# A change to a kernel

A Trainium2 kernel in Tile. Each change is traced through the code before it is run; then its result is given, and at the end why.

## The inputs

From the reference program:

~~~python
D_MODEL = 1024
BATCH = 1
SEQ = 256
DEPTH = 4
GRID_W = 64
CTX_LEN = 256
N_MIXERS = 3
N_GDN_LAYERS = (DEPTH + 2) // 3
N_LRU_LAYERS = (DEPTH + 1) // 3
N_HG_LAYERS = DEPTH // 3
EPS = 1e-6
CONV_W = 4
CONV_PAD = (2, 1)
FFN_HIDDEN = -(-(8 * D_MODEL) // (3 * 256)) * 256
GDN_HEADS = 8
GDN_DK = 128
GDN_DV = 128
GDN_CHUNK = 64
GDN_QKV = GDN_HEADS * (2 * GDN_DK + GDN_DV)
GDN_Z = GDN_HEADS * GDN_DV
GDN_IN = GDN_QKV + GDN_Z + 4 * GDN_HEADS
LRU_WIDTH = D_MODEL
LRU_BLOCKS = 8
LRU_BW = LRU_WIDTH // LRU_BLOCKS
LRU_C = 8.0
HG_HEADS = 8
HG_DK = 128
HG_DV = D_MODEL // HG_HEADS
HG_CHUNK = 64
HG_QK = HG_HEADS * HG_DK
HG_V = HG_HEADS * HG_DV
HG_IN = 3 * HG_QK + 2 * HG_V
kernel_name = 'hybrid_gdn_rglru_hgrn2_flow_block'
~~~

The reference program's inputs, by name, type and shape:

~~~text
x: float32 [1, 256, 1024]
c: float32 [1, 1024]
ctx: float32 [1, 256, 1024]
c_ctx: float32 [1024]
ada_w: float32 [4, 1024, 6144]
ada_b: float32 [4, 6144]
norm_mix: float32 [4, 1024]
norm_ffn: float32 [4, 1024]
norm_final: float32 [1024]
ffn_w1: float32 [4, 1024, 2816]
ffn_w3: float32 [4, 1024, 2816]
ffn_w2: float32 [4, 2816, 1024]
gdn_w_in: float32 [2, 1024, 4128]
gdn_conv: float32 [2, 4, 3072]
gdn_a_log: float32 [2, 2, 8]
gdn_dt_bias: float32 [2, 2, 8]
gdn_norm: float32 [2, 128]
gdn_w_out: float32 [2, 1024, 1024]
lru_w_in: float32 [1, 1024, 2048]
lru_conv_w: float32 [1, 4, 1024]
lru_conv_b: float32 [1, 1024]
lru_w_r: float32 [1, 2, 8, 128, 128]
lru_b_r: float32 [1, 2, 1024]
lru_w_i: float32 [1, 2, 8, 128, 128]
lru_b_i: float32 [1, 2, 1024]
lru_lambda: float32 [1, 2, 1024]
lru_w_out: float32 [1, 1024, 1024]
hg_w_in: float32 [1, 1024, 5120]
hg_lb_logits: float32 [4, 1024]
hg_norm: float32 [1, 128]
hg_w_out: float32 [1, 1024, 1024]
~~~

## The kernel

This version passes the check below. Parts that the changes do not touch are left out, as marked.

~~~python
import numpy as np
import concourse.bass as bass
from concourse import mybir
from concourse.masks import make_identity
F32 = mybir.dt.float32
F32R = mybir.dt.float32r
BF16 = mybir.dt.bfloat16
U32 = mybir.dt.uint32
AF = mybir.ActivationFunctionType
ALU = mybir.AluOpType
PSUM = bass.MemoryType.PSUM
DRAM = bass.MemoryType.DRAM
P = 128
KT = 8
T = 512
TC = 256
DEPTH = 4
NH = 8
HB = 22
EPS = 1e-6
GRID_W = 64
ROWS = 4
GROUPS = ((0, 8), (8, 8), (16, 6))
LRU_GROUPS = ((0, 1), (2, 3), (4, 5), (6, 7))
PRM = {}
# ... lines 26 to 38 left out
NP_ = _layout()
class Net:
    def __init__(self, tc, I, out, layers=(0, 1, 2, 3), dump=None):
        self.tc, self.nc, self.I, self.out = tc, tc.nc, I, out
        self.layers, self.dump = layers, dump
        self.serial, self.ph = 0, "c"
    def nm(self, s):
        self.serial += 1
        return f"{self.ph}_{s}_{self.serial}"
    AHEAD, AHEAD_RAW = 2, 4
# ... lines 49 to 71 left out
    def load(self, src, w, pool=None):
        t = (pool or self.p_raw).tile([P, 1024], F32, tag="raw", name=self.nm("raw"))
        self.nc.sync.dma_start(t[:, :w], src)
        return t
    def load2(self, src):
        t = (self.p_ada or self.p_raw).tile([P, 2, T], F32, tag="raw", name=self.nm("raw"))
        self.nc.sync.dma_start(t, src)
        return t
    def take(self, *key, ahead=None):
        assert self.wplan[self.wpos][0] == key[0] and self.wplan[self.wpos][1] == key[1:], (key, self.wplan[self.wpos])
        self.wpos += 1
        self.fetch(self.AHEAD if ahead is None else ahead)
        return self.wready.pop(0)
    def fetch(self, ahead=AHEAD):
        nc = self.nc
        n = len(self.wplan)
        while self.wsplit_at < min(n, self.wpos + ahead):
            while self.wload_at < min(n, self.wsplit_at + 1):
                self.wload()
            t, w = self.wraw.pop(0)
            hi = self.p_w.tile([P, 1024], F32R, tag="whi", name=self.nm("whi"))
            lo = self.p_w.tile([P, 1024], F32R, tag="wlo", name=self.nm("wlo"))
            if self.hi_dve:
                nc.vector.tensor_copy(hi[:, :w], t[:, :w])
            else:
                nc.scalar.activation(hi[:, :w], t[:, :w], AF.Copy)
            nc.vector.tensor_tensor(out=lo[:, :w], in0=t[:, :w], in1=hi[:, :w].bitcast(F32), op=ALU.subtract)
            self.wready.append((hi, lo))
            self.wsplit_at += 1
        while self.wload_at < min(n, self.wpos + self.AHEAD_RAW):
            self.wload()
    def wload(self):
        name, idx, w = self.wplan[self.wload_at]
        if name == "w2":
            i, m, k0 = idx
            src = self.I[name][i, m, :, k0 * P : k0 * P + w]
        else:
            src = self.I[name]
            for x in idx:
                src = src[x]
        self.wraw.append((self.load(src, w), w))
        self.wload_at += 1
    def prm(self, name, a=0, b=None):
        at, w = PRM[name]
        return self.prm_t[:, at + a : at + (w if b is None else b)]
    def split(self, hi, lo, src):
        nc = self.nc
        nc.scalar.activation(hi, src, AF.Copy)
        nc.vector.tensor_tensor(out=lo, in0=src, in1=hi.bitcast(F32), op=ALU.subtract)
    def ps(self, tag):
        pool = {"d": self.p_d, "m": self.p_m, "o": self.p_o}[tag]
        return pool.tile([P, T], F32, tag=tag, name=self.nm("ps" + tag))
    def bank(self):
        self.nbank += 1
        return self.ps("ddmmmm"[self.nbank % 6])
# ... lines 127 to 139 left out
    def dense2(self, k1, k2, hs, ps1, ps2):
        w1, w2 = self.take(*k1), self.take(*k2, ahead=1)
        for s in range(2):
            for w, ps in ((w1, ps1), (w2, ps2)):
                self.dense(w, hs, s * TC, (s + 1) * TC, ps)
        return ps1, ps2
    def gather(self, po):
        first = []
        def add(out, lhsT, rhs, stop):
            ins = self.nc.tensor.matmul(out, lhsT, rhs, start=not first, stop=stop, skip_group_check=True)
            if first:
                self.behind(ins, first[0])
            else:
                first.append(ins)
            return ins
        return add
    def tr(self, out, in_):
        k = in_.shape[0]
        self.nc.tensor.transpose(out, in_, self.ident[:k, :k])
    def sigmoid(self, out, in_):
        nc = self.nc
        nc.scalar.activation(out, in_, AF.Exp, scale=-1.0)
        nc.scalar.activation(out, out, AF.Ln, bias=1.0)
        nc.scalar.activation(out, out, AF.Exp, scale=-1.0)
    def consts(self, pool):
        nc = self.nc
        self.prm_t = pool.tile([P, NP_], F32, name="prm")
        nc.sync.dma_start(self.prm_t, self.I["prm"])
        self.sc = pool.tile([P, KT, 32], F32, name="silu_c")
        nc.vector.memset(self.sc, 0.0)
        self.log_exp()
        sg = pool.tile([P, 16], F32, name="sig_c")
# ... lines 172 to 175 left out
        self.pick = pool.tile([P, 2, 32], F32, name="pick")
# ... lines 177 to 179 left out
        self.ident = pool.tile([P, P], F32, name="ident")
        make_identity(nc, self.ident)
        self.ones = pool.tile([P, P], F32, name="ones")
        nc.vector.memset(self.ones, 1.0)
        self.eps = pool.tile([P, 1], F32, name="eps")
        nc.vector.memset(self.eps, EPS)
        self.qeps = pool.tile([P, 1], F32, name="qeps")
        nc.vector.memset(self.qeps, P * EPS * EPS)
        self.tri = []
        for d in range(2):
            self.tri.append(pool.tile([P, P], F32, name=f"tri{d}"))
            self.causal(self.tri[d], self.ones, d, P)
    def causal(self, out, in_, d, n, chunks=1, fill=0.0):
        s = 1 if d == 0 else -1
        pattern = [[s, n]] if chunks == 1 else [[0, chunks], [s, n]]
        self.nc.gpsimd.affine_select(out=out, in_=in_, pattern=pattern, compare_op=ALU.is_ge, fill=fill, base=0, channel_multiplier=-s)
    def ada(self, i, summed):
        nc = self.nc
        mod = self.p_mod.tile([P, 48, 2], F32, tag="mod", name=f"mod{i}")
        self.mod[i] = mod
        for g in range(3):
            ps = self.ps("o")
            load = lambda kt, a: self.load(self.I["ada"][i, kt * P : (kt + 1) * P, g * 2048 + a * 1024 : g * 2048 + (a + 1) * 1024], 1024, self.p_ada)
            if summed:
                acc = [[self.p_ada.tile([P, 1024], F32, tag=f"acc{a}{s}", bufs=1, name=self.nm("acc")) for s in range(2)] for a in range(2)]
                for a in range(2):
                    for kt in range(KT):
                        w = load(kt, a)
                        for s in range(2):
                            o, c = acc[a][s], self.sc[:, kt, s : s + 1]
                            if kt == 0:
                                ins = nc.vector.tensor_scalar_mul(o, w, c)
# ... lines 212 to 216 left out
                for s in range(2):
                    for j in range(4):
                        nc.tensor.matmul(ps[32 * j : 32 * j + 32, :], self.pick[:, s, :], acc[j // 2][s][:, (j % 2) * T : (j % 2 + 1) * T],
                                         start=(s == 0), stop=(s == 1), tile_position=(0, 32 * j), skip_group_check=True)
                self.ada_out(i, g, ps, range(4))
# ... lines 222 to 233 left out
    def ada_out(self, i, g, ps, js):
        nc = self.nc
        sb = self.p_mod.tile([P, T], F32, tag="adasb", bufs=2, name=self.nm("adasb"))
        tp = self.ps("o")
        if len(js) == 4:
            nc.scalar.copy(sb, ps)
        else:
            nc.gpsimd.memset(sb, 0.0)
            for j in js:
                nc.scalar.copy(sb[32 * j : 32 * j + 32, :], ps[32 * j : 32 * j + 32, :])
        for q in range(4):
            self.tr(tp[:, q * P : (q + 1) * P], sb[:, q * P : (q + 1) * P])
        step = js[1] - js[0]
        pick = slice(js[0], js[-1] + 1, step)
        nc.vector.tensor_tensor(
            out=self.mod[i][:, g * 16 : (g + 1) * 16, :].rearrange("p (j q) s -> p q j s", q=4)[:, :, pick],
            in0=tp.rearrange("p (q j r) -> p q j r", q=4, j=4)[:, :, pick, 0:2],
            in1=self.prm(f"ada{i}", g * 16, (g + 1) * 16).rearrange("p (j q) -> p q j", q=4)[:, :, pick].unsqueeze(3).to_broadcast([P, 4, len(js), 2]),
            op=ALU.add)
    def step_ada(self, n=1):
        for _ in range(min(n, self.ada_left)):
            next(self.ada_gen)
            self.ada_left -= 1
    def start_ada(self, i, summed):
        self.ada_gen, self.ada_left = self.ada(i, summed), 51 if summed else 54
    def stats_begin(self, pool, ahead_x=3):
        self.ahead_x = ahead_x
        self.np_ = pool
        self.acc = [pool.tile([P, TC], F32, name=self.nm("acc")) for _ in range(2)]
        self.sq = [None, None]
    def stats_add(self, n, s):
        nc = self.nc
        x = self.x[n][:, s * TC : (s + 1) * TC]
        if n == 0:
            nc.scalar.activation(self.acc[s], x, AF.Square)
            return
        sq = self.np_.tile([P, TC], F32, tag="sq", bufs=4, name=self.nm("sq"))
        nc.scalar.activation(sq, x, AF.Square)
        if n < KT - 1:
            nc.vector.tensor_tensor(out=self.acc[s], in0=self.acc[s], in1=sq, op=ALU.add)
        else:
            self.sq[s] = sq
    def rstd(self, s):
        nc = self.nc
        ps = self.ps("m")
        nc.tensor.matmul(ps[:, :TC], self.ones, self.acc[s], start=True, stop=False)
        nc.tensor.matmul(ps[:, :TC], self.ones, self.sq[s], start=False, stop=True)
        r = self.np_.tile([P, TC], F32, tag=f"r{s}", bufs=1, name=self.nm("r"))
        nc.scalar.activation(r, ps[:, :TC], AF.Ln, bias=self.eps, scale=1.0 / 1024)
        nc.scalar.activation(r, r, AF.Exp, scale=-0.5)
        return r
    def behind(self, ins, first):
        self.tc.add_manual_dep(ins.ins, first.ins.name, mybir.DependencyInfo(mybir.DependencyClass.NoSync, mybir.DependencyReason.DATA), reason="order")
    def log_exp(self, last=None):
        ins = self.nc.scalar.preload_act_table_set("natural_log_exp_and_others")
        self.tc.keep_in_program_order(ins)
        if last is not None:
            self.behind(ins, last)
    def norm_mod(self, i, which, s, perm, ks=range(KT), r=None):
# ... lines 293 to 296 left out
        A = pool.tile([P, KT], F32, name=self.nm("A"))
        a, b = ks[0], ks[-1] + 1
        nc.vector.scalar_tensor_tensor(out=A[:, a:b], in0=mod[:, m0 + 8 + a : m0 + 8 + b, s], scalar=1.0, in1=self.prm(f"{which}{i}", a, b), op0=ALU.add, op1=ALU.mult)
        if r is None:
            r = self.rstd(s)
        tok = slice(s * TC, (s + 1) * TC)
        p = s == 1 and perm
        view = (lambda t: t.rearrange("p (r c) -> p r c", r=ROWS)) if p else (lambda t: t)
        dst = (lambda t: t.rearrange("p (c r) -> p r c", r=ROWS)) if p else (lambda t: t)
        for k in ks:
            hi, lo = self.h[k]
            bias, scale = mod[:, m0 + k, s : s + 1], A[:, k : k + 1]
            xr = pool.tile([P, TC], F32, tag="xr", bufs=self.ahead_x, name=self.nm("xr"))
            (nc.gpsimd if k % 2 else nc.vector).tensor_tensor(out=xr, in0=self.x[k][:, tok], in1=r, op=ALU.mult)
            hf = pool.tile([P, TC], F32, tag="hf", bufs=3, name=self.nm("hf"))
            if k % 3 == 1:
                nc.vector.tensor_scalar(out=hf, in0=xr, scalar1=scale, scalar2=bias, op0=ALU.mult, op1=ALU.add)
            else:
                nc.scalar.activation(hf, xr, AF.Identity, bias=bias, scale=scale)
            nc.scalar.activation(dst(hi[:, tok]), view(hf), AF.Copy)
            nc.vector.tensor_tensor(out=dst(lo[:, tok]), in0=view(hf), in1=dst(hi[:, tok].bitcast(F32)), op=ALU.subtract)
    def resid(self, ps, i, m, n, ss, perm=False, stats=False):
        nc = self.nc
        for s in ss:
            a, b = s * TC, (s + 1) * TC
            o, src = self.x[n][:, a:b], ps[:, a:b]
            if s == 1 and perm:
                o = o.rearrange("p (r c) -> p r c", r=ROWS)
                src = src.rearrange("p (c r) -> p r c", r=ROWS)
            self.mark = nc.vector.scalar_tensor_tensor(out=o, in0=src, scalar=self.mod[i][:, m * 8 + n, s : s + 1], in1=o, op0=ALU.mult, op1=ALU.add)
            if stats:
                self.stats_add(n, s)
# ... lines 329 to 344 left out
    def out_proj(self, wname, j, i, hs, ctx, perm):
        self.ph = f"L{i}op"
        self.nbank = 4
        with self.tc.tile_pool(name=self.nm("norm"), bufs=1) as pool:
            self.stats_begin(pool)
            self.last_blocks(lambda n: (wname, j, n), hs, ctx,
                             lambda ps, n, ss: self.resid(ps, i, 2, n, ss, perm, True),
                             lambda s: self.norm_mod(i, "nffn", s, False))
    def ffn(self, i, ctx, after):
# ... lines 354 to 356 left out
        with self.tc.tile_pool(name=self.nm("ada"), bufs=2) as self.p_ada, self.tc.tile_pool(name=self.nm("ffn"), bufs=1) as pool:
# ... lines 358 to 360 left out
            def some_ada(slabs):
                due[0] += slabs * steps
                while due[0] >= 1:
                    due[0] -= 1
                    self.step_ada()
            def up(g):
                k0, n = GROUPS[g]
                for hb in range(k0, k0 + n):
# ... lines 369 to 374 left out
                    s = pool.tile([P, T], F32, tag="s1", bufs=2, name=self.nm("s1"))
                    self.silu_ins = nc.scalar.activation(s[:, t0:T], p1[:, t0:T], AF.Silu)
                    gf = pool.tile([P, T], F32, tag="gf", bufs=2, name=self.nm("gf"))
                    self.mark = nc.vector.tensor_tensor(out=gf[:, t0:T], in0=s[:, t0:T], in1=p3[:, t0:T], op=ALU.mult)
                    hi = pool.tile([P, T], F32R, tag="ghi", bufs=14, name=self.nm("ghi"))
                    lo = pool.tile([P, T], F32R, tag="glo", bufs=14, name=self.nm("glo"))
# ... lines 381 to 384 left out
            def down(g):
                k0, n = GROUPS[g]
                hs = [gs[k0 + b] for b in range(n)]
                ss = (0, 1) if ctx else (1,)
                if g == 2:
                    self.ph = f"L{i}d"
                    self.last_blocks(lambda m: ("w2", i, m, k0), hs, ctx, lambda ps, m, ss: self.resid(ps, i, 5, m, ss, False, True), after)
                    return
                for m in range(KT):
                    ps = self.dense(self.take("w2", i, m, k0), hs, t0, T, self.bank())
                    self.resid(ps, i, 5, m, ss)
                    some_ada(1)
            up(0)
            down(0)
            up(1)
            down(1)
            up(2)
            self.step_ada(100)
            self.p_ada = None
            self.log_exp(self.silu_ins)
            with self.tc.tile_pool(name=self.nm("norm"), bufs=1) as npool:
                self.stats_begin(npool)
                down(2)
    def conv(self, ps, acc, taps, bias=None, s0=0):
        nc = self.nc
        t0 = s0 * TC
        nc.scalar.activation(acc[:, t0:], ps[:, t0:], AF.Identity, scale=taps[2], bias=0.0 if bias is None else bias)
        a = acc.rearrange("p (s l) -> p s l", l=TC)[:, s0:]
        x = ps.rearrange("p (s l) -> p s l", l=TC)[:, s0:]
        for j in (1, 0, 3):
            d = j - 2
            lo, hi = max(0, -d), TC - max(0, d)
            nc.vector.scalar_tensor_tensor(out=a[:, :, lo:hi], in0=x[:, :, lo + d : hi + d], scalar=taps[j], in1=a[:, :, lo:hi], op0=ALU.mult, op1=ALU.add)
    def gdn(self, i, j, ctx, perm):
        nc, tc = self.nc, self.tc
        t0 = 0 if ctx else TC
        c0 = 0 if ctx else 2
        s0 = 0 if ctx else 1
        def proj(nb, a=0):
            ps = self.dense(self.take("w_gin", j, nb, ahead=0), self.h, a, T)
            due[0] += 1.5 if nb < 16 else 2
            while due[0] >= 1:
                due[0] -= 1
                self.step_ada()
            return ps
        due = [0.0]
        def taps(nb):
            at = PRM[f"conv{j}"][0]
            return [self.prm_t[:, at + 24 * tap + nb : at + 24 * tap + nb + 1] for tap in range(4)]
        def silu(p, x, a, tag="e"):
            e = p.tile([P, T], F32, tag=tag, bufs=2, name=self.nm("e"))
            self.sigmoid(e[:, a:], x[:, a:])
            nc.gpsimd.tensor_tensor(out=x[:, a:], in0=x[:, a:], in1=e[:, a:], op=ALU.mult)
            return e
        dr = {k: self.p_dram.tile(list(s), F32, tag=k, name=f"{k}{i}") for k, s in
              (("gd", (16, T)), ("pd", (16, P, T)), ("qd", (NH, P, T)), ("zd", (NH, P, T)), ("xd", (KT, P, T)))}
        if i == 0:
            dr["xd"] = [self.I["xin"][:, k, :] for k in range(KT)]
        else:
            for k in range(KT):
                nc.sync.dma_start(dr["xd"][k], self.x[k])
        vtok = self.x
        with tc.tile_pool(name=self.nm("gdn"), bufs=1) as gp:
            kT = [gp.tile([P, T], F32, name=self.nm("kT")) for _ in range(NH)]
            UN = [[gp.tile([P, 16, P], F32, tag=f"UN{grp}{d}", name=self.nm("UN")) for d in range(2)] for grp in range(2)]
            small = lambda n: gp.tile([P, 4, 16], F32, name=self.nm(n))
            g, beta, gc, egl, negegc, wk, gcb = (small(n) for n in ("g", "beta", "gc", "egl", "negegc", "wk", "gcb"))
            lnk, nk = (gp.tile([P, 4, NH], F32, name=self.nm(n)) for n in ("lnk", "nk"))
            self.ph = f"L{i}ab"
            with tc.tile_pool(name=self.nm("ab"), bufs=1) as p:
                tiny = lambda n: p.tile([P, 4, 16], F32, name=self.nm(n))
                wab, wk0 = self.take("w_gab", j), self.take("w_gin", j, 8, ahead=1)
                ps, k0 = self.ps("d"), self.ps("d")
                wq0 = self.take("w_gin", j, 0, ahead=1) if i == 0 else None
                q0 = self.ps("m") if wq0 else None
                first = [(n, bank, w, self.gather(bank)) for n, bank, w in ((64, ps, wab), (P, k0, wk0), (P, q0, wq0)) if w]
                for a, b, ks in ((0, TC, range(4)), (TC, T, range(4)), (0, T, range(4, 8))) if i == 0 else ((0, TC, range(8)), (TC, T, range(8))):
                    for n, bank, w, add in first:
                        for kt in ks:
                            wh, wl = (t[:, n * kt : n * kt + n] for t in w)
                            hh, hl = (t[:, a:b] for t in self.h[kt])
                            for m, (x, y) in enumerate(((wh, hh), (wl, hh), (wh, hl))):
                                ins = add(bank[:n, a:b], x, y, (b, kt, m) == (T, 7, 2))
                                if bank is q0 and a == 0 and kt == 0 and m == 0:
                                    self.behind(ins, self.ada_pe)
                ab = p.tile([64, T], F32, name=self.nm("ab"))
                nc.scalar.copy(ab, ps[0:64, :])
                tp = self.ps("m")
                for c in range(4):
                    self.tr(tp[:, c * 64 : (c + 1) * 64], ab[:, c * P : (c + 1) * P])
                tv = tp[:, :256].rearrange("p (c k) -> p c k", k=64)
                bc = lambda ap: ap.unsqueeze(1).to_broadcast([P, 4, 16])
                x, e, u, ln = tiny("x"), tiny("e"), tiny("u"), tiny("ln")
                nc.vector.tensor_tensor(out=x, in0=tv[:, :, 0:16], in1=bc(self.prm(f"dtb{j}")), op=ALU.add)
                nc.scalar.activation(beta, tv[:, :, 32:48], AF.Exp, scale=-1.0)
                nc.scalar.activation(gcb, beta, AF.Ln, bias=1.0)
                nc.scalar.activation(beta, gcb, AF.Exp, scale=-1.0)
                nc.scalar.activation(e, x, AF.Abs)
                nc.scalar.activation(e, e, AF.Exp, scale=-1.0)
                nc.vector.tensor_scalar_add(u, e, 1.0)
                nc.scalar.activation(ln, u, AF.Ln)
                nc.vector.scalar_tensor_tensor(out=u, in0=u, scalar=1.0, in1=e, op0=ALU.subtract, op1=ALU.subtract)
                nc.vector.tensor_tensor(out=ln, in0=ln, in1=u, op=ALU.subtract)
                nc.vector.scalar_tensor_tensor(out=x, in0=x, scalar=0.0, in1=ln, op0=ALU.max, op1=ALU.add)
                ea = p.tile([P, 16], F32, name=self.nm("ea"))
                nc.scalar.activation(ea, self.prm(f"alog{j}"), AF.Exp)
                nc.vector.scalar_tensor_tensor(out=g, in0=x, scalar=-1.0, in1=bc(ea), op0=ALU.mult, op1=ALU.mult)
                tp = self.ps("m")
                cv = tp[:, 0:64].rearrange("p (d c h) -> p d c h", d=2, c=4)
                for d in range(2):
                    nc.tensor.matmul(cv[:, d], self.tri[d], g[:, :, 8 * d : 8 * d + 8], start=True, stop=True)
                tl = self.ps("m")
                nc.tensor.matmul(tl[:, 0:64], self.ones, g.rearrange("p c k -> p (c k)"), start=True, stop=True)
                nc.vector.tensor_copy(gc.rearrange("p c (d h) -> p d c h", d=2), cv)
                nc.vector.tensor_tensor(out=gcb, in0=gcb, in1=gc, op=ALU.add)
                tg = self.ps("m")
                gT = p.tile([16, T], F32, name=self.nm("gT"))
                for c in range(4):
                    self.tr(tg[0:16, c * P : (c + 1) * P], gc[:, c, :])
                nc.vector.tensor_copy(gT, tg[0:16, :])
                nc.sync.dma_start(dr["gd"], gT)
                lv = tl[:, 0:64].rearrange("p (c k) -> p c k", c=4)
                nc.vector.tensor_tensor(out=x, in0=lv, in1=gc, op=ALU.subtract)
                nc.scalar.activation(egl, lv, AF.Exp)
                nc.scalar.activation(x, x, AF.Exp)
                nc.scalar.activation(e, gc, AF.Exp)
                nc.vector.tensor_scalar_mul(negegc, e, -1.0)
                nc.vector.tensor_tensor(out=wk, in0=beta, in1=x, op=ALU.mult)
            def gbc(pool, col, tag, bufs, a=0):
                t = pool.tile([P, T], F32, tag=tag, bufs=bufs, name=self.nm("gb"))
                nc.sync.dma_start(t[:, a:], dr["gd"][col : col + 1, a:].to_broadcast([P, T - a]))
                return t
            def head_kq(p, h):
                gbs = [gbc(p, 8 * d + h, f"gb{d}", 2) for d in range(2)]
                v = lambda t: t.rearrange("p (c k) -> p c k", k=P)
                self.ph = f"L{i}kq"
                ps = k0 if h == 0 else proj(8 + h)
                self.conv(ps, kT[h], taps(8 + h))
                self.fetch()
                e = silu(p, kT[h], 0)
                nc.scalar.activation(e, kT[h], AF.Square)
                yield
                self.ph = f"L{i}kq"
                ps = q0 if h == 0 and q0 else proj(h, t0)
                q = p.tile([P, T], F32, tag="q", bufs=2, name=self.nm("q"))
                self.conv(ps, q, taps(h), s0=s0)
                self.fetch()
                silu(p, q, t0, "z")
                nc.sync.dma_start(dr["qd"][h][:, t0:], q[:, t0:])
                yield
                self.ph = f"L{i}kq"
                ss = self.ps("o")
                for c in range(4):
                    nc.tensor.matmul(ss[:, c : c + 1], e[:, c * P : (c + 1) * P], self.ones[:, 0:1], start=True, stop=True)
                nc.scalar.activation(lnk[:, :, h], ss[:, 0:4], AF.Ln, bias=self.eps)
                gk = p.tile([P, 2, 4], F32, tag="gk", bufs=2, name=self.nm("gk"))
                nc.vector.tensor_tensor(out=gk, in0=gcb.rearrange("p c (d h) -> p h d c", d=2)[:, h], in1=lnk[:, :, h].unsqueeze(1).to_broadcast([P, 2, 4]), op=ALU.add)
                yield
                self.ph = f"L{i}kq"
                kk, kq = self.ps("m"), self.ps("m")
                for c in range(4):
                    sl = slice(c * P, (c + 1) * P)
                    nc.tensor.matmul(kk[:, sl], kT[h][:, sl], kT[h][:, sl], start=True, stop=True)
                for c in range(c0, 4):
                    sl = slice(c * P, (c + 1) * P)
                    nc.tensor.matmul(kq[:, sl], kT[h][:, sl], q[:, sl], start=True, stop=True)
                for d in range(2):
                    E = gbs[d]
                    (nc.vector, nc.gpsimd)[d].tensor_tensor(out=v(E), in0=v(E), in1=gk[:, d].unsqueeze(2).to_broadcast([P, 4, P]), op=ALU.subtract)
                    self.causal(v(E), v(E), d, P, 4, -1e30)
                    nc.scalar.activation(E, E, AF.Exp)
                for d in range(2):
                    E = gbs[d]
                    pt = p.tile([P, T], F32, tag=f"pt{d}", bufs=2, name=self.nm("pt"))
                    nc.vector.tensor_tensor(out=UN[h // 4][d][:, 4 * (h % 4) : 4 * (h % 4) + 4, :], in0=v(kk), in1=v(E), op=ALU.mult)
                    nc.vector.tensor_tensor(out=pt[:, t0:], in0=kq[:, t0:], in1=E[:, t0:], op=ALU.mult)
                    nc.sync.dma_start(dr["pd"][8 * d + h][:, t0:], pt[:, t0:])
                yield
            def key_lengths():
                self.ph = f"L{i}kq"
                nc.scalar.activation(nk, lnk, AF.Exp, scale=0.5)
                nc.scalar.activation(lnk, lnk, AF.Exp, scale=-1.0)
                nc.vector.tensor_tensor(out=wk.rearrange("p c (d h) -> p c d h", d=2), in0=wk.rearrange("p c (d h) -> p c d h", d=2),
                                        in1=lnk.unsqueeze(2).to_broadcast([P, 4, 2, 8]), op=ALU.mult)
            def head_v(p, h):
                self.ph = f"L{i}v"
                nb = 16 + h
                ps = proj(nb)
                acc = p.tile([P, T], F32, tag="acc", bufs=2, name=self.nm("vacc"))
                self.conv(ps, acc, taps(nb))
                self.fetch()
                silu(p, acc, 0)
                tp = self.ps("m")
                for c in range(4):
                    self.tr(tp[:, c * P : (c + 1) * P], acc[:, c * P : (c + 1) * P])
                nc.scalar.copy(vtok[h], tp)
                v = vtok[h].rearrange("p (c k) -> p c k", k=P)
                nc.gpsimd.tensor_tensor(out=v, in0=v, in1=nk[:, :, h : h + 1].to_broadcast([P, 4, P]), op=ALU.mult)
            def head_z(p, h):
                self.ph = f"L{i}z"
                ps = proj(24 + h, t0)
                z = p.tile([P, T], F32, tag="e", bufs=2, name=self.nm("z"))
                self.sigmoid(z[:, t0:], ps[:, t0:])
                nc.vector.tensor_tensor(out=z[:, t0:], in0=z[:, t0:], in1=ps[:, t0:], op=ALU.mult)
                self.fetch()
                nc.sync.dma_start(dr["zd"][h][:, t0:], z[:, t0:])
            with tc.tile_pool(name=self.nm("inv"), bufs=1) as ip, tc.tile_pool(name=self.nm("work"), bufs=1) as p:
                invs = [self.inverse(ip, UN[n], f"L{i}i", self.x[6:8]) for n in range(2)]
                def solve(n, last=1):
                    for inv in invs[: last + 1]:
                        while n and next(inv, None) is not None:
                            n -= 1
                before = iter(())
                left = 17
                for h in range(NH):
                    head = head_kq(p, h)
                    for st in range(2):
                        next(head)
                        next(before, None)
                        if (h, st) >= (4, 1):
                            n = min(left, 2 if st == 0 else 1)
                            left -= n
                            solve(n, 0)
                    before = head
                for _ in before:
                    pass
                key_lengths()
                one = {"v": head_v, "z": head_z}
                fill = self.gdn_fill()
                for f, h in fill[0]:
                    solve(4)
                    one[f](p, h)
                solve(1000, 0)
                def out_split(heads):
                    for h in heads:
                        self.split(hs[h][0][:, t0:], hs[h][1][:, t0:], kT[h][:, t0:])
                products = sum(len(f) for f in fill[1:])
                done = []
                for pr in range(4):
                    ch = self.chain(p, dr, gbc, (2 * pr, 2 * pr + 1), kT, vtok, UN, egl, negegc, wk, c0, t0, f"L{i}ch", j)
                    todo = list(fill[1 + pr])
                    for _ in ch:
# ... lines 627 to 634 left out
                    if pr == 1:
                        solve(1000)
                        o = [gp.tile([P, 4, T], F32R, tag=f"UN0{d}", name=self.nm("o")) for d in range(2)]
# ... lines 638 to 643 left out
    def gdn_fill(self):
        return (
            (("v", 0), ("v", 1), ("v", 2), ("z", 0)),
            (("v", 3), ("z", 1)),
            (("v", 4), ("v", 5), ("z", 2), ("z", 3)),
            (("v", 6), ("v", 7), ("z", 4), ("z", 5)),
            (("z", 6), ("z", 7)),
        )
    def inverse(self, ip, UN, ph, spare):
        nc = self.nc
        B = [slice(32 * b, 32 * b + 32) for b in range(4)]
        flat = lambda t: t.rearrange("p a b -> p (a b)")
        def t4(tag, shape=(32, 32)):
            self.ph = ph
            return ip.tile([P, *shape], F32, tag=tag, name=self.nm("i" + tag))
        nd, nd2 = t4("c"), t4("X", (16, 32))
        for b in range(4):
            nc.scalar.copy(nd2[B[b]], UN[1][B[b], :, B[b]])
            nc.scalar.copy(nd[B[b], :, 0:16].rearrange("p i u -> p u i"), UN[0][B[b], :, B[b]])
            yield 1
        nc.vector.transpose(nd[:, :, 16:32].rearrange("p j u -> p u j"), flat(nd2))
        L = t4("b")
        nc.vector.transpose(flat(L), flat(nd))
        W = t4("a")
        nc.gpsimd.memset(W, 0.0)
        nc.gpsimd.memset(flat(W)[:, 0 : 1024 : 33], 1.0)
        yield 1
        tmp = t4("tmp", (256, 1)).rearrange("p a b -> p (a b)")
        for k in range(31):
            r, c = 31 - k, k + 1
            tv = tmp[:, : r * c].rearrange("p (r c) -> p r c", c=c)
            nc.vector.tensor_tensor(out=tv, in0=L[:, k + 1 : 32, k : k + 1].to_broadcast([P, r, c]),
                                    in1=W[:, k : k + 1, 0:c].to_broadcast([P, r, c]), op=ALU.mult)
            nc.vector.tensor_tensor(out=W[:, k + 1 : 32, 0:c], in0=W[:, k + 1 : 32, 0:c], in1=tv, op=ALU.subtract)
            if k % 3 == 2:
                yield 1
# ... lines 680 to 682 left out
        U = [keep[:, :, 0:16], swap[:, :, 16:32]]
        Tr = [swap[:, :, 0:16], keep[:, :, 16:32]]
        yield 1
        for d in range(2):
            for b in range(4):
                nc.scalar.copy(UN[d][B[b], :, B[b]], U[d][B[b]].rearrange("p i u -> p u i"))
            yield 1
        pairs = (((0, 1), (2, 3)), ((1, 0), (3, 2)))
        T64 = [t.rearrange("p (n k) -> p n k", k=64) for t in spare]
        for t in spare:
            nc.gpsimd.memset(t, 0.0)
        mm = nc.tensor.matmul
        x32 = self.ps("m")
# ... lines 696 to 704 left out
        X = t4("X", (16, 32))
        nc.scalar.activation(flat(X), x32, AF.Copy, scale=-1.0)
        yield 1
        u32, tt = self.ps("m"), self.ps("m")
# ... lines 709 to 718 left out
        for d in range(2):
            for a, b in pairs[d]:
                nc.scalar.copy(UN[d][B[a], :, B[b]], uv[B[a], :, :])
            a, b = pairs[d][d]
            col = lambda blk: slice(32 * blk - 64 * d, 32 * blk - 64 * d + 32)
            for blk in (a, b):
                for qt in range(2):
                    nc.scalar.copy(T64[qt][B[blk], :, col(blk)], Tr[d][B[blk]].rearrange("p k u -> p u k")[:, 8 * qt : 8 * qt + 8])
            for qt in range(2):
                nc.scalar.copy(T64[qt][B[b], :, col(a)], tv[B[b], 8 * qt : 8 * qt + 8, :])
            yield 1
        lo, hi = slice(0, 64), slice(64, 128)
        for qt in range(2):
            x64 = self.ps("m")
# ... lines 733 to 737 left out
            X = t4("X", (8, 64))
            nc.scalar.activation(flat(X), x64, AF.Copy, scale=-1.0)
            yield 1
            u64 = self.ps("m")
            uv = u64.rearrange("p (u k) -> p u k", k=64)
            for n in range(8):
                u = 8 * qt + n
                mm(uv[lo, n, :], X[hi, n, :], UN[0][hi, u, hi], start=True, stop=True, tile_position=(64, 0))
                mm(uv[hi, n, :], X[lo, n, :], UN[1][lo, u, lo], start=True, stop=True, tile_position=(0, 64))
            qs = slice(8 * qt, 8 * qt + 8)
            nc.scalar.copy(UN[0][lo, qs, hi], uv[lo])
            nc.scalar.copy(UN[1][hi, qs, lo], uv[hi])
            yield 1
    def chain(self, p, dr, gbc, heads, kT, vtok, UN, egl, negegc, wk, c0, t0, ph, j):
# ... lines 752 to 754 left out
        def load(src, tag, bufs=2):
            t = p.tile([P, T], F32, tag=tag, bufs=bufs, name=self.nm(tag))
            nc.sync.dma_start(t[:, t0:], src[:, t0:])
            return t
        pt, qt, qq, ktok, po, add = {}, {}, {}, {}, {}, {}
        for h in heads:
            q = load(dr["qd"][h], "q")
            for d in range(2):
                pt[h, d] = load(dr["pd"][8 * d + h], f"pt{d}")
                gb = gbc(p, 8 * d + h, f"gb{d}", 2, t0)
                nc.scalar.activation(gb[:, t0:], gb[:, t0:], AF.Exp)
                nc.vector.tensor_tensor(out=gb[:, t0:], in0=gb[:, t0:], in1=q[:, t0:], op=ALU.mult)
                qt[h, d] = gb
            qq[h] = q
            nc.scalar.activation(q[:, t0:], q[:, t0:], AF.Square, scale=P * EPS ** 0.5)
            tp = self.ps("m")
            for c in range(4):
                self.tr(tp[:, c * P : (c + 1) * P], kT[h][:, c * P : (c + 1) * P])
            ktok[h] = p.tile([P, T], F32, tag="ktok", bufs=2, name=self.nm("ktok"))
            nc.scalar.copy(ktok[h], tp)
        yield 1
        self.ph = ph
# ... lines 777 to 781 left out
        S = {}
        tile = lambda tag, h, d: p.tile([P, P], F32, tag=f"{tag}{h % 2}{d}", name=self.nm(tag))
        for n in range(4):
            self.ph = ph
            sl, r = {}, {}
            for h, d in chains:
                c = orders[d][n]
                sl[h, d] = slice(c * P, (c + 1) * P)
            if n:
                ks = {}
                for h, d in chains:
                    ks[h, d] = self.ps("m")
                    mm(ks[h, d][:, :P], kT[h][:, sl[h, d]], S[h, d], start=True, stop=True)
                for h, d in chains:
                    r[h, d] = tile("ry", h, d)
                    nc.vector.scalar_tensor_tensor(out=r[h, d], in0=ks[h, d][:, :P], scalar=negegc[:, orders[d][n], 8 * d + h : 8 * d + h + 1],
                                                   in1=vtok[h][:, sl[h, d]], op0=ALU.mult, op1=ALU.add)
                for h, d in chains:
                    if orders[d][n] >= c0:
                        add[h](po[h][:, sl[h, d]], S[h, d], qt[h, d][:, sl[h, d]], False)
            else:
                for h, d in chains:
                    r[h, d] = vtok[h][:, sl[h, d]]
            yp = {}
            for h, d in chains:
# ... lines 807 to 809 left out
            for h, d in chains:
                c = orders[d][n]
                if n < 3:
                    y2[h, d] = tile("y2", h, d)
                    nc.scalar.activation(y2[h, d], yp[h, d][:, :P], AF.Copy, scale=wk[:, c, 8 * d + h : 8 * d + h + 1])
                if c >= c0:
                    y[h, d] = tile("ry", h, d)
                    nc.vector.tensor_copy(y[h, d], yp[h, d][:, :P])
            if n < 3:
                for h, d in chains:
                    sp = self.ps("m")
                    mm(sp[:, :P], ktok[h][:, sl[h, d]], y2[h, d], start=True, stop=True)
                    if n == 0:
                        S[h, d] = tile("S", h, d)
# ... lines 824 to 827 left out
            for h, d in chains:
                if orders[d][n] >= c0:
                    add[h](po[h][:, sl[h, d]], y[h, d], pt[h, d][:, sl[h, d]], d == 1)
            yield 1
        self.ph = ph
# ... lines 833 to 836 left out
    def head_norm(self, p, po, z, w, t0, out, qq=None):
        nc = self.nc
        sq = p.tile([P, T], F32, tag="osq", name=self.nm("osq"))
        nc.scalar.activation(sq[:, t0:T], po[:, t0:T], AF.Square)
        if qq is not None:
            nc.vector.tensor_tensor(out=sq[:, t0:T], in0=sq[:, t0:T], in1=qq[:, t0:T], op=ALU.add)
        ps = self.ps("m")
        nc.tensor.matmul(ps[:, t0:T], self.ones, sq[:, t0:T], start=True, stop=True)
        nc.scalar.activation(sq[:, t0:T], ps[:, t0:T], AF.Ln, bias=self.eps if qq is None else self.qeps, scale=1.0 / P)
        nc.scalar.activation(sq[:, t0:T], sq[:, t0:T], AF.Exp, scale=-0.5)
        nc.vector.tensor_tensor(out=sq[:, t0:T], in0=po[:, t0:T], in1=sq[:, t0:T], op=ALU.mult)
        nc.vector.scalar_tensor_tensor(out=out[:, t0:T], in0=sq[:, t0:T], scalar=w, in1=z[:, t0:T], op0=ALU.mult, op1=ALU.mult)
    def lru(self, i, perm):
        nc, tc = self.nc, self.tc
        self.ph = f"L{i}m"
        with tc.tile_pool(name=self.nm("lruh"), bufs=1) as hp:
            hs = [(hp.tile([P, T], F32R, name=self.nm("lhi")), hp.tile([P, T], F32R, name=self.nm("llo"))) for _ in range(KT)]
            with tc.tile_pool(name=self.nm("lru"), bufs=1) as p:
                sp, e, u, neg, pos = (p.tile([P, 16], F32, name=f"lam{k}") for k in range(5))
                lam = self.prm("lam")
                nc.scalar.activation(e, lam, AF.Abs)
                nc.scalar.activation(e, e, AF.Exp, scale=-1.0)
                nc.vector.tensor_scalar_add(u, e, 1.0)
                nc.scalar.activation(sp, u, AF.Ln)
                nc.vector.scalar_tensor_tensor(out=u, in0=u, scalar=1.0, in1=e, op0=ALU.subtract, op1=ALU.subtract)
                nc.vector.tensor_tensor(out=sp, in0=sp, in1=u, op=ALU.subtract)
                nc.vector.tensor_scalar(out=e, in0=lam, scalar1=-1.0, scalar2=0.0, op0=ALU.mult, op1=ALU.max)
                nc.vector.tensor_tensor(out=sp, in0=sp, in1=e, op=ALU.add)
                nc.vector.tensor_scalar_mul(neg, sp, -8.0)
                nc.vector.tensor_scalar_mul(pos, sp, 8.0)
                t2 = lambda tag, bufs, dt=F32: p.tile([P, T], dt, tag=tag, bufs=bufs, name=self.nm(tag))
# ... lines 868 to 872 left out
    def lru_blocks(self, i, t2, neg, pos, hs):
# ... lines 874 to 876 left out
        def x_products(blks):
            if blks[0] == 0:
                ps = self.dense2(("w_lin", 8), ("w_lin", 9), self.h, self.ps("d"), self.ps("d"))
            else:
                ps = [self.dense(self.take("w_lin", 8 + b), self.h) for b in blks]
            px.update(zip(blks, ps))
        def conv(b):
            xc[b] = t2("xc", 4)
            self.conv(px[b], xc[b], [self.prm("lcw", 8 * tap + b, 8 * tap + b + 1) for tap in range(4)], self.prm("lcb", b, b + 1))
            xs[b] = t2("xhi", 3, F32R), t2("xlo", 3, F32R)
            nc.vector.tensor_copy(xs[b][0], xc[b])
            nc.gpsimd.tensor_tensor(out=xs[b][1], in0=xc[b], in1=xs[b][0].bitcast(F32), op=ALU.subtract)
        def gate_products(blks):
            for b in blks:
                if b == 7:
                    continue
                pg[b] = self.dense(self.take("w_lin", b), self.h, ps=self.ps("o"))
        def gelu(b):
            gate[b] = t2("gate", 4)
            nc.scalar.activation(gate[b], pg[b], AF.Gelu_apprx_tanh)
        def root(b, d):
            nc.scalar.activation(tt[b, d], tt[b, d], AF.Ln)
            nc.scalar.activation(tt[b, d], tt[b, d], AF.Exp, scale=0.5)
        x_products(LRU_GROUPS[0])
        for b in LRU_GROUPS[0]:
            conv(b)
        gate_products(LRU_GROUPS[0])
        for n, blks in enumerate(LRU_GROUPS):
# ... lines 905 to 910 left out
            for b, d in bd:
                for which, store, bias in ((0, rr, "lbr"), (1, ii, "lbi")):
                    ps = self.ps("m")
                    at = 4 * (b % 2) + 2 * d + which
                    self.dense([w[:, at * P : (at + 1) * P] for w in wg], [xs[b]], ps=ps)
                    store[b, d] = t2(f"g{which}", 6)
                    nc.scalar.activation(store[b, d], ps, AF.Sigmoid, bias=self.prm(bias, 8 * d + b, 8 * d + b + 1))
                nc.gpsimd.tensor_tensor(out=ii[b, d], in0=ii[b, d], in1=xc[b], op=ALU.mult)
            for b, d in bd:
                tt[b, d] = t2("t", 6)
                nc.scalar.activation(tt[b, d], rr[b, d], AF.Tanh, scale=pos[:, 8 * d + b : 8 * d + b + 1])
            if after:
                x_products(after)
# ... lines 924 to 926 left out
            for b, d in bd:
                a = rr[b, d]
                nc.scalar.activation(a, a, AF.Exp, scale=neg[:, 8 * d + b : 8 * d + b + 1])
                a2 = t2("a2", 2)
                if after:
# ... lines 932 to 944 left out
            for b in blks:
                hd = []
                for d in range(2):
                    a, bb = rr[b, d], ii[b, d]
                    (nc.gpsimd if not after and d == 1 else nc.vector).tensor_tensor(out=bb, in0=bb, in1=tt[b, d], op=ALU.mult)
                    hh = tt[b, d]
                    if d == 0:
# ... lines 952 to 956 left out
                    hd.append(hh)
                (nc.gpsimd if after else nc.vector).tensor_tensor(out=hd[0], in0=hd[0], in1=hd[1], op=ALU.add)
                nc.vector.tensor_tensor(out=hd[0], in0=hd[0], in1=gate[b], op=ALU.mult)
                if after:
                    nc.vector.tensor_copy(hs[b][0], hd[0])
                else:
                    nc.scalar.copy(hs[b][0], hd[0])
                nc.vector.tensor_tensor(out=hs[b][1], in0=hd[0], in1=hs[b][0].bitcast(F32), op=ALU.subtract)
    def hgrn(self, i, perm):
        nc, tc = self.nc, self.tc
        self.ph = f"L{i}m"
        CH = 64
        mm = nc.tensor.matmul
        with tc.tile_pool(name=self.nm("hgh"), bufs=1) as hp:
            hs = [(hp.tile([P, T], F32R, name=self.nm("hhi")), hp.tile([P, T], F32R, name=self.nm("hlo"))) for _ in range(KT)]
            with tc.tile_pool(name=self.nm("hg"), bufs=1) as gp, tc.tile_pool(name=self.nm("hgt"), bufs=2) as p:
                lg = self.prm("lbl").rearrange("p (l b) -> p l b", l=4)
                mx, sm, lb, om, no = (gp.tile([P, 8], F32, name=f"hl{k}") for k in range(5))
                ex = gp.tile([P, 4, 8], F32, name="hex")
                nc.vector.tensor_tensor(out=mx, in0=lg[:, 0], in1=lg[:, 1], op=ALU.max)
                nc.vector.tensor_tensor(out=mx, in0=mx, in1=lg[:, 2], op=ALU.max)
                nc.vector.tensor_tensor(out=mx, in0=mx, in1=lg[:, 3], op=ALU.max)
                nc.vector.tensor_tensor(out=ex, in0=lg, in1=mx.unsqueeze(1).to_broadcast([P, 4, 8]), op=ALU.subtract)
                nc.scalar.activation(ex, ex, AF.Exp)
                nc.vector.tensor_tensor(out=lb, in0=ex[:, 1], in1=ex[:, 2], op=ALU.add)
                nc.vector.tensor_tensor(out=sm, in0=ex[:, 0], in1=lb, op=ALU.add)
# ... lines 983 to 988 left out
                for d in range(2):
                    t = gp.tile([P, T], F32, name=f"rm{d}")
                    nc.gpsimd.memset(t, 1.0)
                    nc.gpsimd.memset(t.rearrange("p (c l) -> p c l", l=CH)[:, :, 0 if d == 0 else CH - 1], 0.0)
                    rm.append(t)
                    m = gp.tile([P, CH], F32, name=f"hm{d}")
                    for half in range(2):
                        q = slice(64 * half, 64 * half + 64)
                        self.causal(m[q, :], self.ones[q, :CH], d, CH)
                    mask.append(m.bitcast(U32))
                AT = [[gp.tile([P, 4, P], F32, name=f"AT{d}{b}") for b in range(2)] for d in range(2)]
# ... lines 1000 to 1003 left out
                t2 = lambda tag, bufs=2: p.tile([P, T], F32, tag=tag, bufs=bufs, name=self.nm(tag))
                halves = [slice(0, 64), slice(64, 128)]
                def proj(nb):
                    return self.dense(self.take("w_hin", nb), self.h)
                def values(h):
# ... lines 1009 to 1019 left out
                    v = p.tile([P, 4, 256], F32, tag="vtok", name=self.nm("vtok"))
# ... lines 1021 to 1023 left out
                for h in range(NH):
# ... lines 1025 to 1045 left out
                    for d in range(2):
# ... lines 1047 to 1058 left out
                        dec = p.tile([P, 8, 2], F32, tag=f"dec{d}", name=self.nm("dec"))
# ... lines 1060 to 1078 left out
                        ktok = p.tile([P, 4, P], F32, tag="ktok", name=self.nm("ktok"))
                        nc.scalar.copy(ktok.rearrange("p c k -> p (c k)"), tp)
                        if d == 1:
                            both = p.tile([P, 4, P], F32, tag="both", bufs=1, name=self.nm("both"))
# ... lines 1083 to 1092 left out
                        for c in seq:
# ... lines 1094 to 1098 left out
                            new = p.tile([P, P], F32, tag=f"S{d}", bufs=7, name=self.nm("S"))
# ... lines 1100 to 1103 left out
                            S = new
# ... lines 1105 to 1111 left out
    def final(self):
        nc = self.nc
        self.ph = "fin"
        r = self.rstd(1)
        for k in range(KT):
            o = self.np_.tile([P, TC], F32, tag="xr", bufs=3, name=self.nm("o"))
            nc.vector.scalar_tensor_tensor(out=o, in0=self.x[k][:, TC:T], scalar=self.prm("nfin", k, k + 1), in1=r, op0=ALU.mult, op1=ALU.mult)
            nc.sync.dma_start(self.out[:, k, :], o)
    def mix_norm(self, i, s, *part):
        self.ph = f"L{i}n"
        self.norm_mod(i, "nmix", s, i % 2 == 1, *part)
    def run(self):
        nc, tc = self.nc, self.tc
        with (
            tc.tile_pool(name="const", bufs=1) as pc,
            tc.tile_pool(name="xh", bufs=1) as px,
            tc.tile_pool(name="raw", bufs=4) as self.p_raw,
            tc.tile_pool(name="w", bufs=3) as self.p_w,
            tc.tile_pool(name="mod", bufs=2) as self.p_mod,
            tc.tile_pool(name="dram", bufs=1, space=DRAM) as self.p_dram,
            tc.tile_pool(name="psd", bufs=2, space=PSUM) as self.p_d,
            tc.tile_pool(name="psm", bufs=4, space=PSUM) as self.p_m,
            tc.tile_pool(name="pso", bufs=2, space=PSUM) as self.p_o,
        ):
# ... lines 1136 to 1138 left out
            self.x = [px.tile([P, T], F32, name=f"x{k}") for k in range(KT)]
            self.h = [(px.tile([P, T], F32R, name=f"hhi{k}"), px.tile([P, T], F32R, name=f"hlo{k}")) for k in range(KT)]
# ... lines 1141 to 1144 left out
            with tc.tile_pool(name="norm0", bufs=1) as pool, tc.tile_pool(name="ada0", bufs=8) as self.p_ada:
# ... lines 1146 to 1171 left out
                def after(s):
                    if self.dump is not None and s == 1:
                        for k in range(KT):
                            nc.sync.dma_start(self.dump[i][:, k, :], self.x[k])
                    if n + 1 < len(self.layers):
                        self.mix_norm(self.layers[n + 1], s)
                    elif s == 1:
                        self.final()
                self.ffn(i, ctx, after)
def _cols(v):
    return np.asarray(v).reshape(-1, P).T
def _blocks(w):
    w = np.asarray(w)
    k, n = w.shape
    return np.ascontiguousarray(w.reshape(k // P, P, n // P, P).transpose(2, 1, 0, 3).reshape(n // P, P, k))
# ... lines 1187 to 1189 left out
    def put(name, v):
        at, w = PRM[name]
        assert v.shape[1] == w, name
        prm[:, at : at + w] = v
# ... lines 1194 to 1239 left out
def kernel(**inputs):
# ... lines 1241 to 1245 left out
    ins = {k: nc.dram_tensor(f"in_{k}", v.shape, F32, kind="ExternalInput").ap() for k, v in arrays.items()}
    out = nc.dram_tensor("out_0", (P, KT, TC), F32, kind="ExternalOutput").ap()
# ... lines 1248 to 1253 left out
~~~

## The check

Each version is built for the chip and then run in the instruction-level simulator with its race detector on. The run must end, and the outputs must be finite and agree with the reference within bounds. A version can fail by a data race, a semaphore race, a deadlock, NaN or inf, wrong values, a read of memory that it has not written, or a refusal by the build. The simulator fills memory that was never written with NaN and refuses most reads of bytes that still belong to an earlier tile. Tile gives a tile its slot at its first write; tiles of one tag take their slots in the order in which the code first writes them, while other ready work may be reordered; a deadlock over slots is found when the kernel is built.

## Change 1, to the kernel above

~~~diff
--- before.py
+++ after.py
@@ -431,10 +431,10 @@
         def taps(nb):
             at = PRM[f"conv{j}"][0]
             return [self.prm_t[:, at + 24 * tap + nb : at + 24 * tap + nb + 1] for tap in range(4)]
-        def silu(p, x, a, tag="e"):
+        def silu(p, x, a, tag="e", on=nc.gpsimd):
             e = p.tile([P, T], F32, tag=tag, bufs=2, name=self.nm("e"))
             self.sigmoid(e[:, a:], x[:, a:])
-            nc.gpsimd.tensor_tensor(out=x[:, a:], in0=x[:, a:], in1=e[:, a:], op=ALU.mult)
+            on.tensor_tensor(out=x[:, a:], in0=x[:, a:], in1=e[:, a:], op=ALU.mult)
             return e
         dr = {k: self.p_dram.tile(list(s), F32, tag=k, name=f"{k}{i}") for k, s in
               (("gd", (16, T)), ("pd", (16, P, T)), ("qd", (NH, P, T)), ("zd", (NH, P, T)), ("xd", (KT, P, T)))}
@@ -538,7 +538,7 @@
                     nc.tensor.matmul(ss[:, c : c + 1], e[:, c * P : (c + 1) * P], self.ones[:, 0:1], start=True, stop=True)
                 nc.scalar.activation(lnk[:, :, h], ss[:, 0:4], AF.Ln, bias=self.eps)
                 gk = p.tile([P, 2, 4], F32, tag="gk", bufs=2, name=self.nm("gk"))
-                nc.vector.tensor_tensor(out=gk, in0=gcb.rearrange("p c (d h) -> p h d c", d=2)[:, h], in1=lnk[:, :, h].unsqueeze(1).to_broadcast([P, 2, 4]), op=ALU.add)
+                nc.vector.scalar_tensor_tensor(out=gk, in0=gcb.rearrange("p c (d h) -> p h d c", d=2)[:, h], scalar=-1.0, in1=lnk[:, :, h].unsqueeze(1).to_broadcast([P, 2, 4]), op0=ALU.mult, op1=ALU.subtract)
                 yield
                 self.ph = f"L{i}kq"
                 kk, kq = self.ps("m"), self.ps("m")
@@ -550,9 +550,9 @@
                     nc.tensor.matmul(kq[:, sl], kT[h][:, sl], q[:, sl], start=True, stop=True)
                 for d in range(2):
                     E = gbs[d]
-                    (nc.vector, nc.gpsimd)[d].tensor_tensor(out=v(E), in0=v(E), in1=gk[:, d].unsqueeze(2).to_broadcast([P, 4, P]), op=ALU.subtract)
-                    self.causal(v(E), v(E), d, P, 4, -1e30)
-                    nc.scalar.activation(E, E, AF.Exp)
+                    for c in range(4):
+                        nc.scalar.activation(v(E)[:, c], v(E)[:, c], AF.Exp, bias=gk[:, d, c : c + 1])
+                    self.causal(v(E), v(E), d, P, 4)
                 for d in range(2):
                     E = gbs[d]
                     pt = p.tile([P, T], F32, tag=f"pt{d}", bufs=2, name=self.nm("pt"))
@@ -573,13 +573,13 @@
                 acc = p.tile([P, T], F32, tag="acc", bufs=2, name=self.nm("vacc"))
                 self.conv(ps, acc, taps(nb))
                 self.fetch()
-                silu(p, acc, 0)
+                silu(p, acc, 0, on=nc.vector)
                 tp = self.ps("m")
                 for c in range(4):
                     self.tr(tp[:, c * P : (c + 1) * P], acc[:, c * P : (c + 1) * P])
-                nc.scalar.copy(vtok[h], tp)
-                v = vtok[h].rearrange("p (c k) -> p c k", k=P)
-                nc.gpsimd.tensor_tensor(out=v, in0=v, in1=nk[:, :, h : h + 1].to_broadcast([P, 4, P]), op=ALU.mult)
+                for c in range(4):
+                    sl = slice(c * P, (c + 1) * P)
+                    nc.scalar.activation(vtok[h][:, sl], tp[:, sl], AF.Copy, scale=nk[:, c, h : h + 1])
             def head_z(p, h):
                 self.ph = f"L{i}z"
                 ps = proj(24 + h, t0)
~~~

### Trace

1. The hunks, in order.
 - `silu` gains `on=nc.gpsimd`. The gating multiply runs on that engine. Buffers: `x` and the tag "e"/"z" tile.
 - `gk` changes from `gcb + lnk` to `gcb * -1.0 - lnk`. Same [P, 2, 4] tile, tag "gk", bufs=2.
 - The [P, 512] subtract into `E`, the mask with fill -1e30 and one `Exp` become four [P, 128] `Exp` calls with a per-partition bias, followed by the mask with fill 0.0. Buffers: tags gb0 and gb1.
 - `head_v` calls `silu(p, acc, 0, on=nc.vector)`.
 - `scalar.copy(vtok[h], tp)` and the GpSimd scaling by `nk` become four `AF.Copy` activations with `scale=nk[:, c, h : h + 1]`, from the PSUM tile `tp` to `self.x[h]`.

2. Engine argument. Inside `gdn`, `nc, tc = self.nc, self.tc` stands before `def silu`, so the default `on=nc.gpsimd` is evaluated with `nc` bound. The calls for kT and q keep GpSimd. For V, `x` is `acc` and `e` is a `p` tile, both SBUF F32 [P, 512]. A two-input multiply on VectorE is legal, and both inputs start at partition 0, so the two-quadrant hazard does not arise. `e` is written in full by `sigmoid(e[:, 0:], x[:, 0:])` before the multiply. The next reader is the transpose of `acc[:, c * P ...]`, a tracked read of the same tile. Closed.

3. Sign of `gk`. For h=0, `gcb.rearrange("p c (d h) -> p h d c", d=2)[:, 0]` is [P, 2, 4]. `lnk[:, :, 0].unsqueeze(1)` broadcasts to [P, 2, 4]. `op0=ALU.mult` with -1.0 gives -gcb, and `op1=ALU.subtract` then gives -gcb - lnk. The old exponent was gb - (gcb + lnk); the new one is gb + (-gcb - lnk). These are equal, also at h=7. `lnk[:, :, h]` is written by the `Ln` activation just above. `gcb` was completed in the "ab" pool block. Closed on sign and shape.

4. Four activations. `v(E)` is [P, 4, 128], so `v(E)[:, c]` is [P, 128] for c=0, 1, 2 and 3. The bias `gk[:, d, c : c + 1]` is [P, 1] F32 in SBUF, a per-partition pointer operand that ScalarE accepts. c=0 covers columns 0:128, c=2 covers 256:384 and c=3 covers 384:512, together all 512. `gbc` was called with a=0, so every column came from `dr["gd"]`. In-place use at identical addresses is elementwise. Closed.

5. Does any tile keep a slot too long? `gk` has 2 slots. Head h takes one in stage three and reads it in stage four. The outer loop runs two steps of the new head, alternating with the remaining steps of `before`. Thus head h finishes its last reads before head h+1 writes its gk. The last reader of gk is now a ScalarE activation instead of a Vector or GpSimd subtract, still tracked. No new tile or tag exists. Deadlock is closed.

6. Mask after the exponential. `self.causal(v(E), v(E), d, P, 4)` uses `fill=0.0`, pattern `[[0, 4], [s, 128]]` and multiplier -s. For d=0 it keeps column t >= partition s. Kept entries hold exp(gc[t] - gcb[s] - lnk[s]); rejected ones become 0. Before, rejected entries became exp(-1e30) = 0. If every exponential is finite, E is the same matrix. The products `v(kk) * v(E)` and `kq * E` follow the mask in program order on E and are tracked.

7. Are the exponentials in the rejected half finite? `g` is -exp(alog) * softplus(x), negative at each token. `cv[:, d]` is the matmul with `tri[d]` over 128 rows, so gc is a cumulative sum over 128 tokens, not 64. For d=0 and partition s=127, column t=0, the exponent is gc[0] - gc[127] + ln(beta[127]) - ln(|k|^2 + eps). The difference is minus the sum of g over 127 tokens, hence positive. Fp32 exp overflows just above 88.7. That takes a mean decay of about 0.7 per token, before the two logarithm terms. For d=1 the opposite triangle has the same exposure.

8. What decay rates arise? `alog`, `dtb` and the projection come from `setup_inputs`, whose draws are not printed. With exp(alog) near 1 and softplus near 0.8, 127 tokens give about 100. With rates up to 16 and softplus near 0.1, they give about 200. Over 8 heads, 2 directions and the GDN layers, one such head suffices. The passing order placed -1e30 in these cells before `Exp`, so this half was never exponentiated. The new order has no clamp or maximum in front of `Exp`.

9. Would the mask remove an inf in time? As a selection, fill 0.0 replaces it and the outputs stay finite. The inf is nevertheless the written result of `nc.scalar.activation(v(E)[:, c], ...)`, held in SBUF and read by `affine_select`. The check's text requires finite outputs; whether an intermediate inf also stops the simulator is not printed. The Trainium skill's ScalarE page gives special-value results (±0/NaN/±Inf) per function, and nothing there bounds exp to finite values.

10. Values. `nk` is written by `key_lengths()`, called before the `fill[0]` loop, so V heads read a complete nk. `AF.Copy` with a [P, 1] scale is already the form of `y2` in `chain`. The token on partition p of chunk c pairs with `nk[:, c, h]`, as in the removed broadcast. `tp` is a full [P, 512] PSUM bank, filled by four transposes and read by ScalarE, which may read PSUM. The slices c=0..3 fill all of `vtok[h]`. For h=6 and 7 the buffers `self.x[6:8]` are also `spare`; `fill[3]` reaches them after `solve(1000)` at pr == 1. Closed.

11. Weighing. Signs, shapes, slots and engines all close. The riskiest new access is the ScalarE `Exp` over the unmasked triangle. Line 6 closes it only as selection of finite numbers, and a cumulative decay over 128 tokens can plausibly pass 88. The forecast is an inf on the way, with real uncertainty because the input draws and the treatment of intermediate inf are unseen.

Verdict before the run: it produces NaN or inf (chance of passing: 45 in 100).

### Result

The version produced NaN or inf.

~~~text
NonfiniteError: dt.float32@L0ab_gb_133_625_set:[[512, 128], [1, 128]]_acted has 85 nonfinite elements, 0.518798828125%
~~~

## Trying a fix

Steps 7 and 8 found it: the message's `gb` tile of L0ab is `E`, and 85 nonfinite elements of 128 x 128 are the 0.5188% in one chunk's `Exp` output. A repair can mask with -1e30 before `Exp`, keeping the folded bias.

~~~diff
--- before.py
+++ after.py
@@ -551,7 +551,7 @@
                 for d in range(2):
                     E = gbs[d]
+                    self.causal(v(E), v(E), d, P, 4, -1e30)
                     for c in range(4):
                         nc.scalar.activation(v(E)[:, c], v(E)[:, c], AF.Exp, bias=gk[:, d, c : c + 1])
-                    self.causal(v(E), v(E), d, P, 4)
                 for d in range(2):
                     E = gbs[d]
~~~

Rejected cells hold -1e30 when `Exp` reads them, and the finite bias from `gk` leaves them far below underflow, so they become 0. Kept cells get the exponents of the passing kernel, up to rounding. No tile, tag or slot is added, and Tile tracks the select and the four in-place activations on `E`. The remaining risk is a later fault in the `head_v` scaling or a missed value bound, which looks small. Chance of passing: 91 in 100.

The patched version passed the check.

The pass confirms that masking `E` before the four `Exp` calls removes the nonfinite result and exposes no further fault that the check reports; the patched version was not run on a chip. This cures the fault, since no rejected cell is exponentiated unmasked. It gives up only the late mask with fill 0.0. The bias folded from `gk`, the `on=nc.vector` gating and the scaled copies into `vtok[h]` stay, none tested alone.

## Why change 1 failed

The rule comes from the message together with the check: a ScalarE activation's own nonfinite result already fails, even if a later mask would overwrite it. Before the change, the mask with fill -1e30 stood ahead of `Exp`, so in the rejected half `Exp` read -1e30 and gave 0.

On a chip the late mask would likely replace the inf with 0. That was not run, so harm there is unsettled.

The trace in hindsight. Steps 7 and 8 decided it, and the arithmetic holds: 88.7 / 127 is about 0.70 per token, 127 × 0.8 about 102, and 127 × 1.6 about 203. One step has a false count. Step 4 lists c=0, c=2 and c=3 as "together all 512"; those three cover 384 columns, and c=1 (128:256) completes the 512. Step 8 also says that the rejected half "was never exponentiated"; `Exp` did run there, on -1e30, as step 6 has it, and only the large exponents were kept from it. Step 8 rested on input draws that are not printed, and its rates were guesses. The first result settles that doubt, and the one in step 9: here an intermediate inf does stop the check. Step 9's claim that fill 0.0 would keep the outputs finite remains not run. The trace named no second fault, and the run of the patched version showed none.

To carry over. When a causal mask moves from before an `Exp` to after it, bound the exponent in the half that the mask rejects, over the whole chunk. Here the check fails on the overflow itself, whatever the mask later overwrites.
